# Two-layer trunk: memory attention, gated convolution, stick-breaking attention and feed-forward blocks

A Trainium2 kernel in raw Bass, and a series of changes to it. Each change is traced through the code, then its result is given.

The kernel runs two layers over 1024 tokens, with the activations held in SBUF in `x` and the weights streamed by SP through three slots of `raw`. Each fp32 operand of `three` is split into a high part, copied by ACT, and a low part, subtracted by the vector engine, so that the tensor engine's `three` adds three products per block in PSUM. Layer 0 mixes tokens with a three-tap gated convolution through `cy` and `cz`. Layer 1 uses causal attention whose weights come from sigmoids in `sig` and a reversed running product in `keep`, after `x` has been spilled to `d_x`. Every engine has its own program, and counting semaphores such as `w_used`, `evacuated` and `conv_step` order the sharing of buffers and banks between engines.

## The inputs

The reference program's inputs, by name, type and shape:

~~~text
x: float32 [1, 1024, 1024]
mem: float32 [1, 256, 1024]
w_in: float32 [2, 1024, 3584]
w_out: float32 [2, 1536, 1024]
w_mem_kv: float32 [2, 1024, 1024]
w_conv: float32 [1, 3, 1024]
w_ffn_in: float32 [2, 1024, 5632]
w_ffn_out: float32 [2, 2816, 1024]
g_mix: float32 [2, 1024]
g_mem: float32 [2, 1024]
g_ffn: float32 [2, 1024]
g_q: float32 [2, 128]
g_k: float32 [2, 128]
~~~

## The kernel

This version passes the check below. Parts that the changes do not touch are left out, as marked.

~~~python
from contextlib import ExitStack
import numpy as np
import concourse.bass as bass
from concourse import mybir
F32 = mybir.dt.float32
F32R = mybir.dt.float32r
ALU = mybir.AluOpType
ACT = mybir.ActivationFunctionType
AX_X = mybir.AxisListType.X
P = 128
SEQ, DM, LAYERS = 1024, 1024, 2
KB = DM // P
HALF = 512
NMEM, MHEADS = 256, 4
SHEAD = 64
FF = 2816
FBLK = FF // P
FGROUPS = FBLK // 2
EPS = 1e-6
UCOLS = KB * P
WSLOTS = 3
MASKED = -1.0e30
A_UNITS = 2 * MHEADS
B_UNITS = MHEADS
C_UNITS = 3 * KB
E_UNITS = 3 * (KB // 2)
F_UNITS = 6 * FGROUPS
LAYER_UNITS = B_UNITS + C_UNITS + E_UNITS + F_UNITS
UNITS = LAYERS * (A_UNITS + LAYER_UNITS)
def pack_weights(w_in, w_out, w_mem_kv, w_ffn_in, w_ffn_out):
    def cols(w, c0, k0=0, kn=KB, n=P):
        return w[k0 * P:(k0 + kn) * P, c0:c0 + n].reshape(kn, P, n).transpose(1, 0, 2).reshape(P, kn * n)
# ... lines 33 to 42 left out
        def gate_up(g, part):
            return [cols(w_ffn_in[i], part * FF + (2 * g + j) * P) for j in range(2)]
# ... lines 45 to 51 left out
def trunk(nc, xT, memT, wpack, vectors, out):
# ... lines 53 to 68 left out
    with ExitStack() as ctx:
        arena_bytes = (nc.sbuf_usable_end - nc.sbuf_base) // 32 * 32 - 64
        arena = ctx.enter_context(nc.sbuf_tensor("arena", [P, arena_bytes // 4], F32))
        arena_start = (nc.sbuf_base - arena_bytes)
        cursor = [0]
        def place(name, shape, dt, offset=None):
            size = 4 * int(np.prod(shape[1:]))
            if offset is None:
                offset = cursor[0]
                cursor[0] += (size + 31) // 32 * 32
            assert offset + size <= arena_bytes, (name, offset, size, arena_bytes)
            return nc.alloc_sbuf_tensor_at(name, shape, dt, offset=arena_start + offset)
        def sem(name):
            return ctx.enter_context(nc.semaphore(name))
# ... lines 83 to 88 left out
        R = place("R", [P, SEQ], F32)
# ... lines 90 to 107 left out
        Z = cursor[0]
# ... lines 109 to 120 left out
        ka_lo = place("ka_lo", [P, MHEADS * NMEM], F32R, Z + 44 * K1)
        va_hi = place("va_hi", [P, 2, MHEADS * P], F32R, Z + 48 * K1)
        va_lo = place("va_lo", [P, 2, MHEADS * P], F32R, Z + 52 * K1)
        msq = place("msq", [P, KB, NMEM], F32, Z + 56 * K1)
        mr = place("mr", [P, NMEM], F32, Z + 64 * K1)
        mrt = place("mrt", [P, NMEM], F32, Z + 65 * K1)
        mask_f = place("mask_f", [P, 2 * P], F32, Z + 66 * K1)
        q_hi = place("q_hi", [P, 2, SEQ], F32R, Z)
        q_lo = place("q_lo", [P, 2, SEQ], F32R, Z + 8 * K1)
        k_hi = place("k_hi", [P, MHEADS * NMEM], F32R, Z + 16 * K1)
        k_lo = place("k_lo", [P, MHEADS * NMEM], F32R, Z + 20 * K1)
        v_hi = place("v_hi", [P, 2, MHEADS * P], F32R, Z + 24 * K1)
        v_lo = place("v_lo", [P, 2, MHEADS * P], F32R, Z + 28 * K1)
# ... lines 134 to 167 left out
        ps = ctx.enter_context(nc.psum_tensor("ps", [P, 8, HALF], F32))
        def banks(b, n=2):
            return ps[:, b:b + n, :].rearrange("p a c -> p (a c)")
        d_kv = nc.dram_tensor("d_kv", (LAYERS, 4, P, MHEADS * NMEM), F32R, kind="Internal").ap()
        d_mo = nc.dram_tensor("d_mo", (LAYERS, 2, MHEADS, P, SEQ), F32R, kind="Internal").ap()
        d_mix = nc.dram_tensor("d_mix", (LAYERS, 2, KB, P, SEQ), F32R, kind="Internal").ap()
        d_x = nc.dram_tensor("d_x", (P, KB, SEQ), F32, kind="Internal").ap()
# ... lines 175 to 226 left out
        pT_hi_ready = sem("pT_hi_ready")
        pT_lo_ready = sem("pT_lo_ready")
        mo_full = sem("mo_full")
        mo_hi_ready = sem("mo_hi_ready")
        mo_lo_ready = sem("mo_lo_ready")
        mo_stored = sem("mo_stored")
        cy_padded = sem("cy_padded")
        conv_step = sem("conv_step")
        cm_hi_ready = sem("cm_hi_ready")
        cm_lo_ready = sem("cm_lo_ready")
        cm_stored = sem("cm_stored")
        x_spilled = sem("x_spilled")
        x_back = sem("x_back")
# ... lines 240 to 266 left out
        def fp(ap):
            return ap.bitcast(F32)
# ... lines 269 to 272 left out
        def split_count(nu, m, h):
            return 2 * KB * nu + (2 * m + h if nu == 2 else KB * h + m) + 1
        def split_order(nu):
            return [(m, h) for m in range(KB) for h in range(2)] if nu == 2 else \
                   [(m, h) for h in range(2) for m in range(KB)]
        CHUNKS_BEFORE = [sum(j % 4 + 1 for j in range(it)) for it in range(9)]
        ITEMS, ROWS, CHUNKS = 8, 16, CHUNKS_BEFORE[8]
        ln = slice(0, HALF), slice(HALF, SEQ)
        @block.sync
        def _(sp):
            sp.dma_start(mem[:], memT).then_inc(mem_in, 16)
            for name, src in vectors:
                dst = {"gain": gain, "taps": taps, "g_heads": g_heads}[name]
                sp.dma_start(dst[:], src).then_inc(consts_in, 16)
            for s in range(WSLOTS):
                sp.dma_start(raw[:, s, :], wpack[s]).then_inc(raw_landed[s], 16)
            for h in range(2):
                sp.dma_start(x[:, :, ln[h]], xT[:, :, ln[h]]).then_inc(x_in, 16)
            with sp.Fori(1, UNITS // WSLOTS) as i:
                for s in range(WSLOTS):
                    sp.wait_ge(w_lo_ready, i * WSLOTS + (s + 1 - WSLOTS))
                    sp.dma_start(raw[:, s, :], wpack[bass.ds(i * WSLOTS + s, 1)].rearrange("a p c -> (a p) c")
                                 ).then_inc(raw_landed[s], 16)
            v_end = base["end", LAYERS - 1][2] - 2 * KB
            for m in range(KB):
                sp.wait_ge(evacuated, v_end + 2 * m + 2)
                sp.dma_start(out[:, m, :], x[:, m, :]).then_inc(out_stored, 16)
            sp.wait_ge(out_stored, 16 * KB)
        @block.gpsimd
        def _(pool):
            pool.memset(ident[:], 0.0).then_inc(ident_steps, 1)
            pool.memset(mask_f[:], MASKED).then_inc(ident_steps, 1)
            pool.memset(mean_all[:], 1.0 / DM).then_inc(consts_made, 1)
            pool.memset(mean_head[:], 1.0 / P).then_inc(consts_made, 1)
            pool.wait_ge(ident_steps, 2)
            pool.affine_select(out=ident[:], in_=ident[:], compare_op=ALU.not_equal, fill=1.0, base=0,
                               pattern=[[-1, P]], channel_multiplier=1).then_inc(ident_steps, 1)
            pool.affine_select(out=mask_f[:], in_=mask_f[:], compare_op=ALU.is_ge,
                               fill=0.0, base=0, pattern=[[1, 2 * P]], channel_multiplier=-1
                               ).then_inc(ident_steps, 1)
            for i in range(LAYERS):
                pool.wait_ge(ka_lo_ready, i + 1)
                pool.wait_ge(evacuated, base["A", i][2] + A_UNITS)
                for n, t in enumerate((ka_hi, ka_lo)):
# ... lines 317 to 326 left out
            for i in range(LAYERS):
                if i > 0:
                    pool.wait_ge(evacuated, base["end", i - 1][2])
                for n, t in enumerate((k_hi, k_lo)):
                    pool.dma_start(t[:], d_kv[i, n]).then_inc(kv_loaded, 16)
# ... lines 332 to 341 left out
                if i % 2 == 0:
                    with pool.Fori(0, KB) as b:
                        pool.wait_ge(cm_lo_ready, b + 1)
                        for n, t in enumerate((cm_hi, cm_lo)):
                            pool.dma_start(d_mix[i, n, bass.ds(b, 1)].rearrange("a p c -> (a p) c"), t[:]
                                           ).then_inc(cm_stored, 16)
                    pool.wait_ge(w_used, base["E", i][0])
                    pool.wait_ge(mo_stored, 32 * MHEADS * (i + 1))
                    pool.wait_ge(cm_stored, 32 * KB)
                    fetch_mixed(i)
                else:
                    def weigh(row, par, r, t):
                        n = 2 * P * (t + 1)
                        pool.wait_ge(scanned, row + 1)
                        pool.wait_ge(sig_ready, row + 1)
                        pool.tensor_tensor(sig[:, par, r, 0:n - 1], sig[:, par, r, 0:n - 1],
                                           keep[:, par, r, 1:n], ALU.mult).then_inc(a_ready, 1)
                    def pair(hp, last):
                        for it in range(ITEMS):
                            if not (last and it == ITEMS - 1):
                                for r in range(2):
                                    weigh(hp * ROWS + (2 * (it + 1) + r), (it + 1) % 2, r, (it + 1) % 4)
                            rows = slice(it // 4 * SHEAD, (it // 4 + 1) * SHEAD)
                            toks = slice(it % 4 * 2 * P, (it % 4 + 1) * 2 * P)
                            pool.wait_ge(so_lo_ready, hp * ITEMS + (it + 1))
                            for n, t in enumerate((so_hi, so_lo)):
                                pool.dma_start(d_mix[i, n, bass.ds(hp, 1), rows, toks].rearrange("a p c -> (a p) c"),
                                               t[rows, it % 2, :]).then_inc(so_stored[it % 2], 16)
# ... lines 370 to 376 left out
                    for p in range(2):
                        pool.wait_ge(so_stored[p], 32 * ITEMS // 2 * KB)
                    fetch_mixed(i)
                    pool.wait_ge(pv_done, CHUNKS * KB)
                    pool.dma_start(x[:], d_x).then_inc(x_back, 16)
        @block.scalar
        def _(act):
            def prep(u, more=0, rounds=0):
                s = u % WSLOTS
                if u >= UNITS:
                    return
                act.wait_ge(raw_landed[s], rounds * 16 + (u // WSLOTS + 1) * 16)
                if u >= WSLOTS:
                    act.wait_ge(w_used, more + (u - WSLOTS + 1))
                act.activation(w_hi[:, s, :], raw[:, s, :], ACT.Copy).then_inc(w_hi_ready, 1)
            def split(nu, m, h):
                i, g = nu // 2, 2 * (nu % 2)
                if nu == 0:
                    act.wait_ge(x_in, 32)
                elif nu == 2:
                    act.wait_ge(evacuated, base["end", 0][2] - 2 * KB + 2 * m + h + 1)
                else:
                    act.wait_ge(evacuated, base["F", i][2])
                act.activation(xg_hi[:, m, ln[h]], x[:, m, ln[h]], ACT.Copy, scale=gain[:, g, i, m:m + 1]
                               ).then_inc(xg_hi_ready, 1)
            def squares_and_root(nu, u0):
# ... lines 403 to 407 left out
                prep(u0 + 2)
                prep(u0 + 3)
                act.wait_ge(stat_full, 2 * nu + 2)
                act.activation(rtmp[:], banks(4), ACT.Sqrt, bias=eps[:, 0:1]).then_inc(root_ready, 1)
            act.wait_ge(ident_steps, 4)
            act.activation(ident_r[:], ident[:], ACT.Copy).then_inc(consts_made, 1)
            act.activation(mask_r[:], mask_f[:], ACT.Copy).then_inc(consts_made, 1)
            prep(0)
            prep(1)
            act.wait_ge(mem_in, 16)
            act.activation(msq[:], mem[:], ACT.Square).then_inc(msq_ready, 1)
            act.wait_ge(mstat_full, 1)
            act.wait_ge(eps_made, 1)
            act.activation(mrt[:], ps[:, 4, 0:NMEM], ACT.Sqrt, bias=eps[:, 0:1]).then_inc(mroot_ready, 1)
            act.wait_ge(consts_in, 48)
            for i in range(LAYERS):
# ... lines 424 to 427 left out
                for m in range(KB):
                    act.activation(mg_hi[:, m, :], mem[:, m, :], ACT.Copy, scale=gain[:, 1, i, m:m + 1]
                                   ).then_inc(mg_hi_ready, 1)
                for n in range(MHEADS):
# ... lines 432 to 444 left out
                act.wait_ge(kn_ready, i + 1)
                act.activation(ka_hi[:], kn[:], ACT.Copy).then_inc(ka_hi_ready, 1)
            for m, h in split_order(0):
                split(0, m, h)
            for i in range(LAYERS):
# ... lines 450 to 453 left out
                def query(h):
                    hd = MHEADS * i + h
                    act.wait_ge(evacuated, v0 + 2 * h + 2)
                    if h >= 2:
                        act.wait_ge(scores_full, 2 * (hd - 1))
                    act.activation(q_hi[:, h % 2, :], qf[:], ACT.Copy).then_inc(q_hi_ready, 1)
                    act.activation(qsq[:], qf[:], ACT.Square).then_inc(qsq_ready, 1)
                    act.wait_ge(rqv_ready, hd + 1)
                    act.activation(rq_s[:], rq_v[:], ACT.Sqrt).then_inc(rqs_ready, 1)
                def attend(h):
                    for half in range(2):
                        hd = MHEADS * i + h
                        n = 2 * hd + half
                        act.wait_ge(nbias_ready, n + 1)
                        if n > 0:
                            act.wait_ge(pT_full, n)
                        for j in range(4):
                            act.activation(prob[:, j, :], banks(4)[:, j * NMEM:(j + 1) * NMEM], ACT.Exp,
                                           bias=nbias[:, j:j + 1],
                                           scale=rq[:, h % 2, 4 * half + j:4 * half + j + 1],
                                           accum_out=psums[:, j:j + 1]).then_inc(exp_done, 1)
                        act.wait_ge(pT_full, n + 1)
                        if n > 0:
                            act.wait_ge(mo_full, n)
                        act.activation(pT_hi[:].rearrange("p a c -> p (a c)"), banks(6), ACT.Copy
                                       ).then_inc(pT_hi_ready, 1)
                        act.wait_ge(mo_full, n + 1)
                        if half == 0 and hd > 0:
                            act.wait_ge(mo_stored, 32 * hd)
                        act.activation(mo_hi[:, ln[half]], ps[:, 2, :], ACT.Copy).then_inc(mo_hi_ready, 1)
                query(0)
                prep(u0 + 4)
# ... lines 486 to 492 left out
                attend(3)
                u0, f0, v0 = base["C", i]
                if i % 2 == 0:
                    with act.Fori(0, KB) as b:
                        for j in range(3):
                            prep(u0 + j + 2, b * 3, b)
                        act.wait_ge(conv_step, b * 5 + 5)
                        act.wait_ge(cm_stored, b * 32)
                        act.activation(cm_hi[:], cz[:], ACT.Copy).then_inc(cm_hi_ready, 1)
                else:
                    def sigmoids(row, par, r, t):
                        n = 2 * P * (t + 1)
                        act.wait_ge(z_full, row + 1)
                        z = banks(2 * r)[:, 0:n]
                        act.activation(keep[:, par, r, 0:n], z, ACT.Sigmoid, scale=-1.0).then_inc(keep_ready, 1)
                        act.activation(sig[:, par, r, 0:n], z, ACT.Sigmoid).then_inc(sig_ready, 1)
                    def project(hp, to, piece):
                        if piece in (1, 3):
                            act.wait_ge(evacuated, hp * 6 + (v0 + piece + 1))
                            dst = (sq_hi, sk_hi)[piece // 2]
                            act.activation(dst[:, to, :], tf[:], ACT.Copy).then_inc(sqk_hi_ready, 1)
                        if piece >= 6:
                            act.wait_ge(vT_full, hp * 2 + (piece - 5))
                            dst = sv[:, to, 4 * (piece - 6):4 * (piece - 5), :, 0:SHEAD]
                            act.activation(dst, ps[:, 7, :].rearrange("p (b h c) -> p b h c", b=4, h=2), ACT.Copy
                                           ).then_inc(vT_hi_ready, 1)
                    def pair(hp, par, last, first=False):
                        for it in range(ITEMS):
                            t, hh = it % 4, it // 4
                            if not last and it % 2 == 1 and it < 6:
                                prep(u0 + 3 + 2 + it // 2, hp * 3, hp)
                            if not (last and it == ITEMS - 1):
                                for r in range(2):
                                    sigmoids(hp * ROWS + (2 * (it + 1) + r), (it + 1) % 2, r, (it + 1) % 4)
                            if not last:
                                project(hp + 1, 1 - par, it)
                            for c in range(t + 1):
                                n = CHUNKS_BEFORE[it] + c
                                act.wait_ge(aT_full, hp * CHUNKS + (n + 1))
                                if not (first and n < 2):
                                    act.wait_ge(pv_done, hp * CHUNKS + (n - 1))
                                act.activation(aT_hi[:, n % 2].rearrange("p a c -> p (a c)"), ps[:, 4 + n % 2, :],
                                               ACT.Copy).then_inc(aT_hi_ready, 1)
                            rows = slice(hh * SHEAD, (hh + 1) * SHEAD)
                            act.wait_ge(pv_done, hp * CHUNKS + CHUNKS_BEFORE[it + 1])
                            act.wait_ge(o_sum_ready, hp * ITEMS + it)
                            act.activation(o_low[rows, :], ps[SHEAD:P, 6, 0:2 * P], ACT.Copy
                                           ).then_inc(o_low_ready, 1)
                            act.wait_ge(o_sum_ready, hp * ITEMS + (it + 1))
                            if not (first and it < 2):
                                act.wait_ge(so_stored[it % 2], hp * (16 * ITEMS) + 32 * (it // 2))
                            act.activation(so_hi[rows, it % 2, :], o_sum[rows, :], ACT.Copy
                                           ).then_inc(so_hi_ready, 1)
                    for piece in range(ITEMS):
                        if piece % 2 == 1 and piece < 6:
                            prep(u0 + 2 + piece // 2)
                        project(0, 0, piece)
                    act.wait_ge(x_spilled, 16)
                    for r in range(2):
# ... lines 552 to 569 left out
                def products(blocks):
                    for blk in range(2):
                        act.wait_ge(prod_ready, blocks + (blk + 1))
                        act.activation(act_hi[:, blk, :], up[:, blk, :], ACT.Copy).then_inc(act_hi_ready, 1)
                silu(0, a0, v0 + 2)
                silu(1, a0, v0 + 4)
# ... lines 576 to 578 left out
                with act.Fori(0, FGROUPS - 1) as g:
# ... lines 580 to 583 left out
                    silu(1, None, v + 4)
                    for j in (4, 5, 6, 7):
                        prep(n + j, g * 6, g * 2)
                    products(g * 2 + (a0 + 2))
                prep(base["end", i][0])
                if i + 1 < LAYERS:
                    for m, h in split_order(nu + 1):
                        split(nu + 1, m, h)
                    prep(base["end", i][0] + 1)
        @block.vector
        def _(dve):
            def prep(u, more=0, rounds=0):
                s = u % WSLOTS
                if u >= UNITS:
                    return
                dve.wait_ge(w_hi_ready, more + (u + 1))
                dve.tensor_tensor(w_lo[:, s, :], raw[:, s, :], fp(w_hi[:, s, :]), ALU.subtract
                                  ).then_inc(w_lo_ready, 1)
            def split(nu, m, h):
                i, g = nu // 2, 2 * (nu % 2)
                dve.wait_ge(xg_hi_ready, split_count(nu, m, h))
                dve.scalar_tensor_tensor(xg_lo[:, m, ln[h]], x[:, m, ln[h]], gain[:, g, i, m:m + 1],
                                         fp(xg_hi[:, m, ln[h]]), ALU.mult, ALU.subtract).then_inc(xg_lo_ready, 1)
# ... lines 607 to 622 left out
            def scaled(dst, b, h):
                dve.tensor_tensor(dst, ps[:, b, :], R[:, ln[h]], ALU.mult).then_inc(evacuated, 1)
# ... lines 625 to 667 left out
            for i in range(LAYERS):
# ... lines 669 to 700 left out
                def attend(h):
                    for half in range(2):
                        n = 2 * (MHEADS * i + h) + half
                        dve.wait_ge(scores_full, n + 1)
                        if n > 0:
                            dve.wait_ge(nbias_ready, n)
                        dve.tensor_reduce(smax[:], banks(4).rearrange("p (j c) -> p j c", j=4), AX_X, ALU.max
                                          ).then_inc(max_ready, 1)
                        dve.wait_ge(max_ready, n + 1)
                        if n > 0:
                            dve.wait_ge(exp_done, 4 * n)
                        dve.scalar_tensor_tensor(nbias[:], smax[:], -1.0, rq[:, h % 2, 4 * half:4 * half + 4],
                                                 ALU.mult, ALU.mult).then_inc(nbias_ready, 1)
                        dve.wait_ge(exp_done, 4 * n + 4)
                        if n > 0:
                            dve.wait_ge(prob_ready, n)
                        dve.reciprocal(rsums[:], psums[:]).then_inc(rsum_ready, 1)
                        dve.wait_ge(rsum_ready, n + 1)
                        dve.tensor_tensor(prob[:], prob[:], rsums[:].unsqueeze(2).to_broadcast([P, 4, NMEM]),
                                          ALU.mult).then_inc(prob_ready, 1)
                        dve.wait_ge(pT_hi_ready, n + 1)
                        dve.tensor_tensor(pT_lo[:].rearrange("p a c -> p (a c)"), banks(6),
                                          fp(pT_hi[:].rearrange("p a c -> p (a c)")), ALU.subtract
                                          ).then_inc(pT_lo_ready, 1)
                        dve.wait_ge(mo_hi_ready, n + 1)
                        dve.tensor_tensor(mo_lo[:, ln[half]], ps[:, 2, :], fp(mo_hi[:, ln[half]]), ALU.subtract
                                          ).then_inc(mo_lo_ready, 1)
# ... lines 728 to 733 left out
                attend(1)
                query(3)
                attend(2)
                attend(3)
                u0, f0, v0 = base["C", i]
                if i % 2 == 0:
                    dve.memset(cy[:, 0:2], 0.0).then_inc(cy_padded, 1)
                    dve.wait_ge(cy_padded, 1)
                    with dve.Fori(0, KB) as b:
                        dve.wait_ge(conv_step, b * 5)
                        for j, dst in enumerate((cb, cc, cu)):
                            prep(u0 + j + 2, b * 3)
                            for h in range(2):
                                if h == 0:
                                    dve.wait_ge(bank_full, b * 3 + (f0 + j + 1))
                                else:
                                    dve.wait_ge(w_used, b * 3 + (u0 + j + 1))
                                scaled(dst[:, ln[h]], 2 * j + h, h)
                        dve.wait_ge(evacuated, b * 6 + (v0 + 6))
                        dve.tensor_tensor(cy[:, 2:], cu[:], cc[:], ALU.mult).then_inc(conv_step, 1)
                        dve.wait_ge(conv_step, b * 5 + 1)
                        dve.wait_ge(cm_lo_ready, b)
                        dve.tensor_scalar(cz[:], cy[:, 2:], taps[:, 2, bass.ds(b, 1)], None, ALU.mult
                                          ).then_inc(conv_step, 1)
                        for j in (1, 0):
                            dve.wait_ge(conv_step, b * 5 + (3 - j))
                            dve.scalar_tensor_tensor(cz[:], cy[:, j:j + SEQ], taps[:, j, bass.ds(b, 1)], cz[:],
                                                     ALU.mult, ALU.add).then_inc(conv_step, 1)
                        dve.wait_ge(conv_step, b * 5 + 4)
                        dve.tensor_tensor(cz[:], cz[:], cb[:], ALU.mult).then_inc(conv_step, 1)
                        dve.wait_ge(cm_hi_ready, b + 1)
                        dve.tensor_tensor(cm_lo[:], cz[:], fp(cm_hi[:]), ALU.subtract).then_inc(cm_lo_ready, 1)
                else:
                    def scan(row, par, r, t):
                        n = 2 * P * (t + 1)
                        dve.wait_ge(keep_ready, row + 1)
                        k = keep[:, par, r, 0:n][:, ::-1]
                        dve.tensor_tensor_scan(k, k, k, 1.0, ALU.mult, ALU.bypass).then_inc(scanned, 1)
                    def project(hp, to, piece):
                        if piece < 6:
                            part, h = piece // 2, piece % 2
                            if h == 0:
                                dve.wait_ge(bank_full, hp * 3 + (f0 + part + 1))
                                if part > 0:
                                    dve.wait_ge(sqk_lo_ready, hp * 2 + part)
                            else:
                                dve.wait_ge(w_used, hp * 3 + (u0 + part + 1))
                            if part == 0:
                                dve.scalar_tensor_tensor(tf[:, ln[h]], ps[:, 7, :], float(SHEAD) ** -0.5,
                                                         R[:, ln[h]], ALU.mult, ALU.mult).then_inc(evacuated, 1)
                            else:
                                scaled(tf[:, ln[h]], 7, h)
                        if piece in (1, 3):
                            hi, lo = ((sq_hi, sq_lo), (sk_hi, sk_lo))[piece // 2]
                            dve.wait_ge(sqk_hi_ready, hp * 2 + (piece // 2 + 1))
                            dve.tensor_tensor(lo[:, to, :], tf[:], fp(hi[:, to, :]), ALU.subtract
                                              ).then_inc(sqk_lo_ready, 1)
                        if piece >= 6:
                            blocks = slice(4 * (piece - 6), 4 * (piece - 5))
                            dve.wait_ge(vT_hi_ready, hp * 2 + (piece - 5))
                            dve.tensor_tensor(sv[:, to, blocks, :, SHEAD:], ps[:, 7, :].rearrange(
                                "p (b h c) -> p b h c", b=4, h=2), fp(sv[:, to, blocks, :, 0:SHEAD]), ALU.subtract
                                              ).then_inc(vT_lo_ready, 1)
                    def pair(hp, par, last):
                        for it in range(ITEMS):
                            t, hh = it % 4, it // 4
                            if not last and it % 2 == 1 and it < 6:
                                prep(u0 + 3 + 2 + it // 2, hp * 3)
                            if not (last and it == ITEMS - 1):
                                for r in range(2):
                                    scan(hp * ROWS + (2 * (it + 1) + r), (it + 1) % 2, r, (it + 1) % 4)
                            if not last:
                                project(hp + 1, 1 - par, it)
                            for c in range(t + 1):
                                n = CHUNKS_BEFORE[it] + c
                                dve.wait_ge(aT_hi_ready, hp * CHUNKS + (n + 1))
                                dve.tensor_tensor(aT_lo[:, n % 2].rearrange("p a c -> p (a c)"), ps[:, 4 + n % 2, :],
                                                  fp(aT_hi[:, n % 2].rearrange("p a c -> p (a c)")), ALU.subtract
                                                  ).then_inc(aT_lo_ready, 1)
                            rows = slice(hh * SHEAD, (hh + 1) * SHEAD)
                            dve.wait_ge(o_low_ready, hp * ITEMS + (it + 1))
                            dve.wait_ge(so_lo_ready, hp * ITEMS + it)
                            dve.tensor_tensor(o_sum[rows, :], ps[0:SHEAD, 6, 0:2 * P], o_low[rows, :], ALU.add
                                              ).then_inc(o_sum_ready, 1)
                            dve.wait_ge(so_hi_ready, hp * ITEMS + (it + 1))
                            dve.tensor_tensor(so_lo[rows, it % 2, :], o_sum[rows, :], fp(so_hi[rows, it % 2, :]),
                                              ALU.subtract).then_inc(so_lo_ready, 1)
                    for piece in range(ITEMS):
                        if piece % 2 == 1 and piece < 6:
                            prep(u0 + 2 + piece // 2)
                        project(0, 0, piece)
                    for r in range(2):
                        scan(r, 0, r, 0)
                    pair(0, 0, False)
                    with dve.Fori(0, KB // 2 - 1) as d:
                        pair(d * 2 + 1, 1, False)
                        pair(d * 2 + 2, 0, False)
                    pair(KB - 1, 1, True)
                u0, f0, v0 = base["E", i]
                if i % 2 == 1:
# ... lines 834 to 864 left out
                def down(f, u, v, j0, after=None):
                    dve.wait_ge(evacuated, v)
                    for n in range(2 * KB):
                        m, h = n // 2, n % 2
                        if n < 2 * KB - 1:
                            dve.wait_ge(bank_full, f + (n + 1))
                        else:
                            dve.wait_ge(w_used, u)
                        dve.tensor_tensor(x[:, m, ln[h]], x[:, m, ln[h]], ps[:, (j0 + n) % 8, :], ALU.add
                                          ).then_inc(evacuated, 1)
                        if after and h == 1 and m > 0:
                            after(m - 1)
                    if after:
                        after(KB - 1)
# ... lines 879 to 886 left out
                with dve.Fori(0, FGROUPS - 1) as g:
# ... lines 888 to 900 left out
                    fill(up, 1, f + 19, more + (n + 6), 24)
                    product(0, b, v + 22)
                    product(1, b, v + 24)
                ue, fe, ve = base["end", i]
                prep(ue)
                if i + 1 < LAYERS:
                    down(fe - 15, ue, ve - 16, 2, after=lambda m: [split(nu + 1, m, h) for h in range(2)])
                    prep(ue + 1)
                else:
                    down(fe - 15, ue, ve - 16, 2)
        @block.tensor
        def _(pe):
            def three(out, whi, wlo, mhi, mlo, start, stop):
                pe.matmul(out, whi, mhi, start=start, stop=False)
                pe.matmul(out, whi, mlo, start=False, stop=False)
                return pe.matmul(out, wlo, mhi, start=False, stop=stop)
            def unit(u, more, bank_of, waits, full, first=None):
                s = u % WSLOTS
                pe.wait_ge(w_lo_ready, more + (u + 1))
                for h in range(2):
                    if waits[h] is not None:
                        pe.wait_ge(evacuated, waits[h])
                    for k in range(KB):
                        if first is not None:
                            pe.wait_ge(xg_lo_ready, split_count(first, k, h))
                        c = slice(k * P, (k + 1) * P)
                        last = three(ps[:, bank_of(h), :], w_hi[:, s, c], w_lo[:, s, c],
                                     xg_hi[:, k, ln[h]], xg_lo[:, k, ln[h]], k == 0, k == KB - 1)
                    last.then_inc(bank_full if h == 0 else w_used, 1)
            def norm(nu):
                pe.wait_ge(acc_added, KB * (nu + 1))
                for h in range(2):
                    pe.matmul(ps[:, 4 + h, :], mean_all[:], acc[:, ln[h]], start=True, stop=True
                              ).then_inc(stat_full, 1)
            pe.wait_ge(consts_made, 4)
            pe.wait_ge(msq_ready, 1)
            for k in range(KB):
# ... lines 938 to 974 left out
            for i in range(LAYERS):
# ... lines 976 to 1048 left out
                else:
                    def z(row, par, p0, r, t, first):
                        if not first:
                            pe.wait_ge(sig_ready, row - 1)
                        hd = slice(p0, p0 + SHEAD)
                        q = slice((2 * t + r) * P, (2 * t + r + 1) * P)
                        n = 2 * P * (t + 1)
                        for c in range(0, n, HALF):
                            w = min(HALF, n - c)
                            o = ps[:, 2 * r + c // HALF, :]
                            final = c + w == n
                            three(o[:, 0:w], sq_hi[hd, par, q], sq_lo[hd, par, q],
                                  sk_hi[hd, par, c:c + w], sk_lo[hd, par, c:c + w], True, not final)
                        m = (2 - r) * P
                        pe.matmul(o[:, w - m:w], ident_r[:], mask_r[:, 0:m], start=False, stop=True
                                  ).then_inc(z_full, 1)
                    def project(hp, piece):
                        if piece < 6:
                            part, h = piece // 2, piece % 2
                            s = (u0 + part) % WSLOTS
                            if h == 0:
                                pe.wait_ge(w_lo_ready, hp * 3 + (u0 + part + 1))
                            pe.wait_ge(evacuated, hp * 6 + (v0 + piece))
                            pe.wait_ge(vT_lo_ready, hp * 2)
                            for k in range(KB):
                                c = slice(k * P, (k + 1) * P)
                                last = three(ps[:, 7, :], w_hi[:, s, c], w_lo[:, s, c],
                                             xg_hi[:, k, ln[h]], xg_lo[:, k, ln[h]], k == 0, k == KB - 1)
                            last.then_inc(bank_full if h == 0 else w_used, 1)
                        else:
                            pe.wait_ge(evacuated, hp * 6 + (v0 + 6))
                            if piece == 7:
                                pe.wait_ge(vT_lo_ready, hp * 2 + 1)
                            for b in range(4):
                                tok = slice((4 * (piece - 6) + b) * P, (4 * (piece - 6) + b + 1) * P)
                                last = pe.transpose(ps[:, 7, b * P:(b + 1) * P], tf[:, tok], ident[:])
                            last.then_inc(vT_full, 1)
                    def turn(hp, it, c, par, first):
                        n = CHUNKS_BEFORE[it] + c
                        if c == 0:
                            pe.wait_ge(a_ready, hp * ROWS + (2 * it + 2))
                        if not (first and n < 2):
                            pe.wait_ge(aT_lo_ready, hp * CHUNKS + (n - 1))
                        for kk in range(2):
                            for r in range(2):
                                k = 2 * c + kk
                                last = pe.transpose(ps[:, 4 + n % 2, (2 * kk + r) * P:(2 * kk + r + 1) * P],
                                                    sig[:, it % 2, r, k * P:(k + 1) * P], ident[:])
                        last.then_inc(aT_full, 1)
                    def weighted(hp, it, c, par):
                        n, t = CHUNKS_BEFORE[it] + c, it % 4
                        pe.wait_ge(aT_lo_ready, hp * CHUNKS + (n + 1))
                        if c == 0:
                            pe.wait_ge(o_sum_ready, hp * ITEMS + it)
                        for kk in range(2):
                            v = sv[:, par, 2 * c + kk, it // 4, :]
                            o = ps[:, 6, 0:2 * P]
                            pe.matmul(o, v, aT_hi[:, n % 2, kk, :], start=(c == 0 and kk == 0), stop=False)
                            last = pe.matmul(o, v, aT_lo[:, n % 2, kk, :], start=False, stop=(c == t and kk == 1))
                        last.then_inc(pv_done, 1)
                    def pair(hp, par, last, first=False):
                        for it in range(ITEMS):
                            t = it % 4
                            if it < ITEMS - 1:
                                for r in range(2):
                                    z(hp * ROWS + (2 * (it + 1) + r), par, (it + 1) // 4 * SHEAD, r, (it + 1) % 4,
                                      False)
                            elif not last:
                                pe.wait_ge(sqk_lo_ready, hp * 2 + 4)
                                for r in range(2):
                                    z(hp * ROWS + (ROWS + r), 1 - par, 0, r, 0, False)
                            if not last:
                                project(hp + 1, it)
                            if it == 0:
                                pe.wait_ge(vT_lo_ready, hp * 2 + 2)
                            turn(hp, it, 0, par, first)
                            for c in range(t + 1):
                                if c < t:
                                    turn(hp, it, c + 1, par, first)
                                weighted(hp, it, c, par)
                    for piece in range(ITEMS):
                        project(0, piece)
                    pe.wait_ge(sqk_lo_ready, 2)
                    for r in range(2):
                        z(r, 0, 0, r, 0, True)
                    pair(0, 0, False, first=True)
                    with pe.Fori(0, KB // 2 - 1) as d:
                        pair(d * 2 + 1, 1, False)
                        pair(d * 2 + 2, 0, False)
                    pair(KB - 1, 1, True)
                u0, f0, v0 = base["E", i]
                pe.wait_ge(evacuated, v0)
                pe.wait_ge(e_early, 64 * (i + 1))
                pe.wait_ge(e_late, 32 * (i + 1))
                with pe.Fori(0, KB // 2) as pm:
# ... lines 1144 to 1155 left out
                    for a in range(2):
                        for h in range(2):
                            for k in range(MHEADS):
                                c = slice((2 * k + a) * P, (2 * k + a + 1) * P)
                                last = three(ps[:, 2 * a + h, :], w_hi[:, s, c], w_lo[:, s, c],
                                             me_hi[:, k, ln[h]], me_lo[:, k, ln[h]], False, k == MHEADS - 1)
                            last.then_inc(w_used if a == 1 and h == 1 else bank_full, 1)
                u0, f0, v0 = base["F", i]
                pe.wait_ge(evacuated, v0)
                def down(n, more, blocks, v, j0):
                    for j in range(2):
                        pe.wait_ge(w_lo_ready, more + (n + j + 1))
                    pe.wait_ge(act_lo_ready, blocks)
                    for q in range(2 * KB):
                        m, h = q // 2, q % 2
                        pe.wait_ge(evacuated, v + (q - 5))
                        for j in range(2):
                            s, c = (n + j) % WSLOTS, slice(m * P, (m + 1) * P)
                            last = three(ps[:, (j0 + q) % 8, :], w_hi[:, s, c], w_lo[:, s, c],
                                         act_hi[:, j, ln[h]], act_lo[:, j, ln[h]], j == 0, j == 1)
                        if q < 2 * KB - 1:
                            last.then_inc(bank_full, 1)
                        else:
                            last.then_inc(w_used, 2)
# ... lines 1180 to 1193 left out
def kernel(x, mem, w_in, w_out, w_mem_kv, w_conv, w_ffn_in, w_ffn_out, g_mix, g_mem, g_ffn, g_q, g_k):
    import concourse.bacc as bacc
    from concourse.bass_utils import run_bass_kernel_spmd
    def blocks(v):
        v = np.asarray(v)
        return np.ascontiguousarray(np.moveaxis(v.reshape(*v.shape[:-1], KB, P), -1, 0))
# ... lines 1200 to 1209 left out
    ap = {n: nc.dram_tensor(n, a.shape, F32, kind="ExternalInput").ap() for n, a in arrays.items()}
    out = nc.dram_tensor("out", (P, KB, SEQ), F32, kind="ExternalOutput").ap()
# ... lines 1212 to 1216 left out
~~~

## The check

Each version is built for the chip and then run in the instruction-level simulator with its race detector on. The run must end, and the outputs must be finite and agree with the reference within bounds. A version can fail by a data race (a PSUM bank conflict among them), a semaphore race, a deadlock, NaN or inf, wrong values, a read of memory that it has not written, or a refusal by the build. The simulator fills memory that was never written with NaN and refuses most reads of bytes that still belong to an earlier tile.

## Change 1, to the kernel above

This one passes the check and is taken as given; some later changes start from it.

~~~diff
--- before.py
+++ after.py
@@ -794,7 +794,7 @@
                             dve.tensor_tensor(sv[:, to, blocks, :, SHEAD:], ps[:, 7, :].rearrange(
                                 "p (b h c) -> p b h c", b=4, h=2), fp(sv[:, to, blocks, :, 0:SHEAD]), ALU.subtract
                                               ).then_inc(vT_lo_ready, 1)
-                    def pair(hp, par, last):
+                    def pair(hp, par, last, first=False):
                         for it in range(ITEMS):
                             t, hh = it % 4, it // 4
                             if not last and it % 2 == 1 and it < 6:
@@ -812,7 +812,8 @@
                                                   ).then_inc(aT_lo_ready, 1)
                             rows = slice(hh * SHEAD, (hh + 1) * SHEAD)
                             dve.wait_ge(o_low_ready, hp * ITEMS + (it + 1))
-                            dve.wait_ge(so_lo_ready, hp * ITEMS + it)
+                            if not (first and it == 0):
+                                dve.wait_ge(so_lo_ready, hp * ITEMS + it)
                             dve.tensor_tensor(o_sum[rows, :], ps[0:SHEAD, 6, 0:2 * P], o_low[rows, :], ALU.add
                                               ).then_inc(o_sum_ready, 1)
                             dve.wait_ge(so_hi_ready, hp * ITEMS + (it + 1))
~~~

## Change 2, on top of change 1

~~~diff
--- before.py
+++ after.py
@@ -230,7 +230,6 @@
         mo_hi_ready = sem("mo_hi_ready")
         mo_lo_ready = sem("mo_lo_ready")
         mo_stored = sem("mo_stored")
-        cy_padded = sem("cy_padded")
         conv_step = sem("conv_step")
         cm_hi_ready = sem("cm_hi_ready")
         cm_lo_ready = sem("cm_lo_ready")
@@ -496,9 +495,9 @@
                     with act.Fori(0, KB) as b:
                         for j in range(3):
                             prep(u0 + j + 2, b * 3, b)
-                        act.wait_ge(conv_step, b * 5 + 5)
-                        act.wait_ge(cm_stored, b * 32)
+                        act.wait_ge(conv_step, b * 5 + 6)
                         act.activation(cm_hi[:], cz[:], ACT.Copy).then_inc(cm_hi_ready, 1)
+                        act.wait_ge(cm_stored, b * 32 + 32)
                 else:
                     def sigmoids(row, par, r, t):
                         n = 2 * P * (t + 1)
@@ -535,7 +534,8 @@
                                                ACT.Copy).then_inc(aT_hi_ready, 1)
                             rows = slice(hh * SHEAD, (hh + 1) * SHEAD)
                             act.wait_ge(pv_done, hp * CHUNKS + CHUNKS_BEFORE[it + 1])
-                            act.wait_ge(o_sum_ready, hp * ITEMS + it)
+                            if not (first and it == 0):
+                                act.wait_ge(o_sum_ready, hp * ITEMS + it)
                             act.activation(o_low[rows, :], ps[SHEAD:P, 6, 0:2 * P], ACT.Copy
                                            ).then_inc(o_low_ready, 1)
                             act.wait_ge(o_sum_ready, hp * ITEMS + (it + 1))
@@ -737,10 +737,9 @@
                 attend(3)
                 u0, f0, v0 = base["C", i]
                 if i % 2 == 0:
-                    dve.memset(cy[:, 0:2], 0.0).then_inc(cy_padded, 1)
-                    dve.wait_ge(cy_padded, 1)
+                    dve.memset(cy[:, 0:2], 0.0).then_inc(conv_step, 1)
                     with dve.Fori(0, KB) as b:
-                        dve.wait_ge(conv_step, b * 5)
+                        dve.wait_ge(conv_step, b * 5 + 1)
                         for j, dst in enumerate((cb, cc, cu)):
                             prep(u0 + j + 2, b * 3)
                             for h in range(2):
@@ -763,6 +762,7 @@
                         dve.tensor_tensor(cz[:], cz[:], cb[:], ALU.mult).then_inc(conv_step, 1)
                         dve.wait_ge(cm_hi_ready, b + 1)
                         dve.tensor_tensor(cm_lo[:], cz[:], fp(cm_hi[:]), ALU.subtract).then_inc(cm_lo_ready, 1)
+                        dve.wait_ge(cm_lo_ready, b + 1)
                 else:
                     def scan(row, par, r, t):
                         n = 2 * P * (t + 1)
@@ -825,7 +825,7 @@
                         project(0, 0, piece)
                     for r in range(2):
                         scan(r, 0, r, 0)
-                    pair(0, 0, False)
+                    pair(0, 0, False, first=True)
                     with dve.Fori(0, KB // 2 - 1) as d:
                         pair(d * 2 + 1, 1, False)
                         pair(d * 2 + 2, 0, False)
@@ -1063,14 +1063,15 @@
                         m = (2 - r) * P
                         pe.matmul(o[:, w - m:w], ident_r[:], mask_r[:, 0:m], start=False, stop=True
                                   ).then_inc(z_full, 1)
-                    def project(hp, piece):
+                    def project(hp, piece, first=False):
                         if piece < 6:
                             part, h = piece // 2, piece % 2
                             s = (u0 + part) % WSLOTS
                             if h == 0:
                                 pe.wait_ge(w_lo_ready, hp * 3 + (u0 + part + 1))
                             pe.wait_ge(evacuated, hp * 6 + (v0 + piece))
-                            pe.wait_ge(vT_lo_ready, hp * 2)
+                            if piece == 0 and not first:
+                                pe.wait_ge(vT_lo_ready, hp * 2)
                             for k in range(KB):
                                 c = slice(k * P, (k + 1) * P)
                                 last = three(ps[:, 7, :], w_hi[:, s, c], w_lo[:, s, c],
@@ -1096,10 +1097,10 @@
                                 last = pe.transpose(ps[:, 4 + n % 2, (2 * kk + r) * P:(2 * kk + r + 1) * P],
                                                     sig[:, it % 2, r, k * P:(k + 1) * P], ident[:])
                         last.then_inc(aT_full, 1)
-                    def weighted(hp, it, c, par):
+                    def weighted(hp, it, c, par, first):
                         n, t = CHUNKS_BEFORE[it] + c, it % 4
                         pe.wait_ge(aT_lo_ready, hp * CHUNKS + (n + 1))
-                        if c == 0:
+                        if c == 0 and not (first and it == 0):
                             pe.wait_ge(o_sum_ready, hp * ITEMS + it)
                         for kk in range(2):
                             v = sv[:, par, 2 * c + kk, it // 4, :]
@@ -1126,9 +1127,9 @@
                             for c in range(t + 1):
                                 if c < t:
                                     turn(hp, it, c + 1, par, first)
-                                weighted(hp, it, c, par)
+                                weighted(hp, it, c, par, first)
                     for piece in range(ITEMS):
-                        project(0, piece)
+                        project(0, piece, first=True)
                     pe.wait_ge(sqk_lo_ready, 2)
                     for r in range(2):
                         z(r, 0, 0, r, 0, True)
~~~

The `cy` memset now counts on `conv_step`, the `cm_stored` and `cm_lo_ready` waits gain or move to loop-end positions, and first-round waits are skipped. Two things are to be checked: whether each vector `conv_step` wait between the `cy` product and the last `cz` multiply counts the step it depends on, and whether `cm_hi` and `cm_lo` are rewritten only after their stores have read them.

The memset of `cy[:, 0:2]` now adds 1 to `conv_step`, and each round adds five: the `cy` product brings it to 5b+2, `tensor_scalar` to 5b+3, the two `scalar_tensor_tensor` to 5b+4 and 5b+5, the last multiply to 5b+6. The wait behind the product is still `dve.wait_ge(conv_step, b * 5 + 1)`, the count that the round's opening wait already asked for. In round 0 the memset alone satisfies it, and `dve.wait_ge(cm_lo_ready, b)` counts earlier rounds only.

The Trainium skill's page on VectorE states that consecutive DVE ops are not a safe read-after-write without a semaphore. So `tensor_scalar` reads `cy[:, 2:]` unordered against the product that writes it. The waits `b * 5 + (3 - j)` and `b * 5 + 4` are each one short for `cz` too, but come later in the round.

Pool's two stores add 32 to `cm_stored` per round. ACT waits for `b * 32 + 32` before the next `cm_hi`, and the next `cm_lo` waits for that `cm_hi_ready`. This place holds; the race is on `cy`.

Verdict: it fails with a data race.

Result: the version failed with a data race.

~~~text
RaceCondition: Single-core race (core 0)
READ(cy_108) without proper synchronization with prior op WRITE(cy_108) which is DVE instruction #191, but this READ is only synchronized with DVE instructions through #190.
Prior Instruction I-2821 : DVE TensorTensor wait:S[evacuated]>=R[DVE_tmp_2818] out=[dt.float32@cy_108_set+2:[[1026, 128], [1, 1024]]] in=[dt.float32@cu_107_set:[[1024, 128], [1, 1024]], dt.float32@cc_106_set:[[1024, 128], [1, 1024]]] op=AluOpType.mult  update:S[conv_step]++1
[cut]
~~~

## Change 3, to the kernel above

~~~diff
--- before.py
+++ after.py
@@ -124,7 +124,6 @@
         msq = place("msq", [P, KB, NMEM], F32, Z + 56 * K1)
         mr = place("mr", [P, NMEM], F32, Z + 64 * K1)
         mrt = place("mrt", [P, NMEM], F32, Z + 65 * K1)
-        mask_f = place("mask_f", [P, 2 * P], F32, Z + 66 * K1)
         q_hi = place("q_hi", [P, 2, SEQ], F32R, Z)
         q_lo = place("q_lo", [P, 2, SEQ], F32R, Z + 8 * K1)
         k_hi = place("k_hi", [P, MHEADS * NMEM], F32R, Z + 16 * K1)
@@ -301,13 +300,13 @@
         @block.gpsimd
         def _(pool):
             pool.memset(ident[:], 0.0).then_inc(ident_steps, 1)
-            pool.memset(mask_f[:], MASKED).then_inc(ident_steps, 1)
+            pool.memset(keep[:, 0, 0, 0:2 * P], MASKED).then_inc(ident_steps, 1)
             pool.memset(mean_all[:], 1.0 / DM).then_inc(consts_made, 1)
             pool.memset(mean_head[:], 1.0 / P).then_inc(consts_made, 1)
             pool.wait_ge(ident_steps, 2)
             pool.affine_select(out=ident[:], in_=ident[:], compare_op=ALU.not_equal, fill=1.0, base=0,
                                pattern=[[-1, P]], channel_multiplier=1).then_inc(ident_steps, 1)
-            pool.affine_select(out=mask_f[:], in_=mask_f[:], compare_op=ALU.is_ge,
+            pool.affine_select(out=keep[:, 0, 0, 0:2 * P], in_=keep[:, 0, 0, 0:2 * P], compare_op=ALU.is_ge,
                                fill=0.0, base=0, pattern=[[1, 2 * P]], channel_multiplier=-1
                                ).then_inc(ident_steps, 1)
             for i in range(LAYERS):
@@ -411,7 +410,7 @@
                 act.activation(rtmp[:], banks(4), ACT.Sqrt, bias=eps[:, 0:1]).then_inc(root_ready, 1)
             act.wait_ge(ident_steps, 4)
             act.activation(ident_r[:], ident[:], ACT.Copy).then_inc(consts_made, 1)
-            act.activation(mask_r[:], mask_f[:], ACT.Copy).then_inc(consts_made, 1)
+            act.activation(mask_r[:], keep[:, 0, 0, 0:2 * P], ACT.Copy).then_inc(consts_made, 1)
             prep(0)
             prep(1)
             act.wait_ge(mem_in, 16)
@@ -587,9 +586,9 @@
                     products(g * 2 + (a0 + 2))
                 prep(base["end", i][0])
                 if i + 1 < LAYERS:
+                    prep(base["end", i][0] + 1)
                     for m, h in split_order(nu + 1):
                         split(nu + 1, m, h)
-                    prep(base["end", i][0] + 1)
         @block.vector
         def _(dve):
             def prep(u, more=0, rounds=0):
@@ -904,8 +903,8 @@
                 ue, fe, ve = base["end", i]
                 prep(ue)
                 if i + 1 < LAYERS:
+                    prep(ue + 1)
                     down(fe - 15, ue, ve - 16, 2, after=lambda m: [split(nu + 1, m, h) for h in range(2)])
-                    prep(ue + 1)
                 else:
                     down(fe - 15, ue, ve - 16, 2)
         @block.tensor
~~~

The mask is built in a slice of `keep` instead of `mask_f`, and `prep` of the next layer's second unit moves ahead of `split` and `down`. Two things are to be checked: whether that slice of `keep` stays untouched until `mask_r` is copied, and whether the `w_used` count which the moved `prep` needs can be reached before the vector engine's `down` runs.

`keep` is indexed by two `par`, two `r` and up to 1024 columns, which `place` counts at four bytes each, so 16 KiB per partition, and `sig` likewise: together the 32 KiB of `x`. ACT waits `act.wait_ge(x_spilled, 16)` before the attention whose `sigmoids` fill them, and Pool reloads `x[:]` only after `pool.wait_ge(pv_done, CHUNKS * KB)`. That `x` is put away for just this time shows that they occupy its bytes. At the start SP issues `sp.dma_start(x[:, :, ln[h]], xT[:, :, ln[h]])` with no wait before it, and the two loads fill all of `x`. ACT reads the mask slice once `ident_steps` reaches 4. Nothing orders the load behind that read, so it races with the `mask_r` copy.

With `ue` for `base["end", i][0]`, the moved `prep` makes ACT wait for `w_used` of ue-1. The layer's last `down` lifts it from ue-2 to ue at q = 15, behind `evacuated` of v+10. Those counts come from the vector engine's `down`, now queued behind its own `prep(ue + 1)`, which waits for ACT's `w_hi_ready`. That circle is a second fault, a deadlock closing at the end of layer 0; the load of `x` comes first.

Verdict: it fails with a data race.

Result: the version failed with a data race.

~~~text
RaceCondition: Single-core race (core 0)
WRITE(x_49) without proper synchronization with prior op READ(keep_111) which is Activation instruction #2, but this WRITE is only synchronized with Activation instructions through #0. The current op is SDMA packets on HWDGE queue of SP (qSPDynamicHW) engines 0,1,2,3,4,5,6,7,8,9,10,11,12,13,14,15 (#7 on engine 0).
Prior Instruction I-570 : ACT Activation out=[dt.float32r@mask_r_58_set:[[256, 128], [1, 256]]] in=[dt.float32@keep_111_set:[[4096, 128], [1, 256]], 0, 1, 0] func=ActivationFunctionType.Copy  update:S[consts_made]++1
[cut]
~~~

## Change 4, on top of change 1

~~~diff
--- before.py
+++ after.py
@@ -230,7 +230,6 @@
         mo_hi_ready = sem("mo_hi_ready")
         mo_lo_ready = sem("mo_lo_ready")
         mo_stored = sem("mo_stored")
-        cy_padded = sem("cy_padded")
         conv_step = sem("conv_step")
         cm_hi_ready = sem("cm_hi_ready")
         cm_lo_ready = sem("cm_lo_ready")
@@ -737,10 +736,9 @@
                 attend(3)
                 u0, f0, v0 = base["C", i]
                 if i % 2 == 0:
-                    dve.memset(cy[:, 0:2], 0.0).then_inc(cy_padded, 1)
-                    dve.wait_ge(cy_padded, 1)
+                    dve.memset(cy[:, 0:2], 0.0).then_inc(conv_step, 1)
                     with dve.Fori(0, KB) as b:
-                        dve.wait_ge(conv_step, b * 5)
+                        dve.wait_ge(conv_step, b * 5 + 1)
                         for j, dst in enumerate((cb, cc, cu)):
                             prep(u0 + j + 2, b * 3)
                             for h in range(2):
@@ -751,18 +749,18 @@
                                 scaled(dst[:, ln[h]], 2 * j + h, h)
                         dve.wait_ge(evacuated, b * 6 + (v0 + 6))
                         dve.tensor_tensor(cy[:, 2:], cu[:], cc[:], ALU.mult).then_inc(conv_step, 1)
-                        dve.wait_ge(conv_step, b * 5 + 1)
-                        dve.wait_ge(cm_lo_ready, b)
+                        dve.wait_ge(conv_step, b * 5 + 2)
                         dve.tensor_scalar(cz[:], cy[:, 2:], taps[:, 2, bass.ds(b, 1)], None, ALU.mult
                                           ).then_inc(conv_step, 1)
                         for j in (1, 0):
-                            dve.wait_ge(conv_step, b * 5 + (3 - j))
+                            dve.wait_ge(conv_step, b * 5 + (4 - j))
                             dve.scalar_tensor_tensor(cz[:], cy[:, j:j + SEQ], taps[:, j, bass.ds(b, 1)], cz[:],
                                                      ALU.mult, ALU.add).then_inc(conv_step, 1)
-                        dve.wait_ge(conv_step, b * 5 + 4)
+                        dve.wait_ge(conv_step, b * 5 + 5)
                         dve.tensor_tensor(cz[:], cz[:], cb[:], ALU.mult).then_inc(conv_step, 1)
                         dve.wait_ge(cm_hi_ready, b + 1)
                         dve.tensor_tensor(cm_lo[:], cz[:], fp(cm_hi[:]), ALU.subtract).then_inc(cm_lo_ready, 1)
+                        dve.wait_ge(cm_lo_ready, b + 1)
                 else:
                     def scan(row, par, r, t):
                         n = 2 * P * (t + 1)
@@ -825,7 +823,7 @@
                         project(0, 0, piece)
                     for r in range(2):
                         scan(r, 0, r, 0)
-                    pair(0, 0, False)
+                    pair(0, 0, False, first=True)
                     with dve.Fori(0, KB // 2 - 1) as d:
                         pair(d * 2 + 1, 1, False)
                         pair(d * 2 + 2, 0, False)
@@ -1063,14 +1061,15 @@
                         m = (2 - r) * P
                         pe.matmul(o[:, w - m:w], ident_r[:], mask_r[:, 0:m], start=False, stop=True
                                   ).then_inc(z_full, 1)
-                    def project(hp, piece):
+                    def project(hp, piece, first=False):
                         if piece < 6:
                             part, h = piece // 2, piece % 2
                             s = (u0 + part) % WSLOTS
                             if h == 0:
                                 pe.wait_ge(w_lo_ready, hp * 3 + (u0 + part + 1))
                             pe.wait_ge(evacuated, hp * 6 + (v0 + piece))
-                            pe.wait_ge(vT_lo_ready, hp * 2)
+                            if piece == 0 and not first:
+                                pe.wait_ge(vT_lo_ready, hp * 2)
                             for k in range(KB):
                                 c = slice(k * P, (k + 1) * P)
                                 last = three(ps[:, 7, :], w_hi[:, s, c], w_lo[:, s, c],
@@ -1096,10 +1095,10 @@
                                 last = pe.transpose(ps[:, 4 + n % 2, (2 * kk + r) * P:(2 * kk + r + 1) * P],
                                                     sig[:, it % 2, r, k * P:(k + 1) * P], ident[:])
                         last.then_inc(aT_full, 1)
-                    def weighted(hp, it, c, par):
+                    def weighted(hp, it, c, par, first):
                         n, t = CHUNKS_BEFORE[it] + c, it % 4
                         pe.wait_ge(aT_lo_ready, hp * CHUNKS + (n + 1))
-                        if c == 0:
+                        if c == 0 and not (first and it == 0):
                             pe.wait_ge(o_sum_ready, hp * ITEMS + it)
                         for kk in range(2):
                             v = sv[:, par, 2 * c + kk, it // 4, :]
@@ -1126,9 +1125,9 @@
                             for c in range(t + 1):
                                 if c < t:
                                     turn(hp, it, c + 1, par, first)
-                                weighted(hp, it, c, par)
+                                weighted(hp, it, c, par, first)
                     for piece in range(ITEMS):
-                        project(0, piece)
+                        project(0, piece, first=True)
                     pe.wait_ge(sqk_lo_ready, 2)
                     for r in range(2):
                         z(r, 0, 0, r, 0, True)
~~~

The `cy` memset counts on `conv_step` with the vector waits renumbered, the `cm_lo_ready` wait moves to the loop's end, and several first-round waits are skipped. Two things are to be checked: whether ACT's `conv_step` wait of `b * 5 + 5` covers the last multiply into `cz` before `cm_hi` is copied, and whether `cz` is rewritten only after the `cm_lo` subtraction has read it.

The memset gives `conv_step` its first count, and each round gives five: the `cy` product reaches 5b+2, `tensor_scalar` 5b+3, the two `scalar_tensor_tensor` 5b+4 and 5b+5, and `dve.tensor_tensor(cz[:], cz[:], cb[:], ALU.mult)` 5b+6. The vector engine's own waits, `b * 5 + 2`, `b * 5 + (4 - j)` and `b * 5 + 5`, follow this numbering. ACT's line does not: `act.wait_ge(conv_step, b * 5 + 5)` is met when the j = 0 tap is done. Its other wait, `act.wait_ge(cm_stored, b * 32)`, concerns earlier stores and is zero in round 0. So ACT copies `cz` into `cm_hi` while the multiply by `cb` may still be writing it, a race on `cz` in the first round.

The next write of `cz` is the following round's `tensor_scalar`. Before it stands `dve.wait_ge(cm_lo_ready, b + 1)` at the loop's end, and `cm_lo_ready` rises once per round, at the subtraction. That subtraction waited for `cm_hi_ready` of `b + 1`, so ACT's read is covered as well. The rewriting of `cz` is ordered; the read by ACT is not.

Verdict: it fails with a data race.

Result: the version failed with a data race.

~~~text
RaceCondition: Single-core race (core 0)
READ(cz_109) without proper synchronization with prior op WRITE(cz_109) which is DVE instruction #195, but this READ is only synchronized with DVE instructions through #194.
Prior Instruction I-2852 : DVE TensorTensor wait:S[conv_step]>=R[DVE_tmp_2849] out=[dt.float32@cz_109_set:[[1024, 128], [1, 1024]]] in=[dt.float32@cz_109_set:[[1024, 128], [1, 1024]], dt.float32@cb_105_set:[[1024, 128], [1, 1024]]] op=AluOpType.mult  update:S[conv_step]++1
Current Instruction I-888 : ACT Activation wait:S[cm_stored]>=R[Activation_tmp_885] out=[dt.float32r@cm_hi_110_set:[[1024, 128], [1, 1024]]] in=[dt.float32@cz_109_set:[[1024, 128], [1, 1024]], 0, 1, 0] func=ActivationFunctionType.Copy  update:S[cm_hi_ready]++1
~~~

## Change 5, to the kernel above

~~~diff
--- before.py
+++ after.py
@@ -1062,14 +1062,15 @@
                         m = (2 - r) * P
                         pe.matmul(o[:, w - m:w], ident_r[:], mask_r[:, 0:m], start=False, stop=True
                                   ).then_inc(z_full, 1)
-                    def project(hp, piece):
+                    def project(hp, piece, first=False):
                         if piece < 6:
                             part, h = piece // 2, piece % 2
                             s = (u0 + part) % WSLOTS
                             if h == 0:
                                 pe.wait_ge(w_lo_ready, hp * 3 + (u0 + part + 1))
                             pe.wait_ge(evacuated, hp * 6 + (v0 + piece))
-                            pe.wait_ge(vT_lo_ready, hp * 2)
+                            if piece == 0 and not first:
+                                pe.wait_ge(vT_lo_ready, hp * 2)
                             for k in range(KB):
                                 c = slice(k * P, (k + 1) * P)
                                 last = three(ps[:, 7, :], w_hi[:, s, c], w_lo[:, s, c],
~~~

The tensor engine's `project` gains a `first` argument, False by default, and its wait for `hp * 2` on `vT_lo_ready` now stands at piece 0 alone instead of at pieces 0 to 5. Two things are to be checked: whether the piece 0 wait keeps pieces 1 to 5 from overwriting PSUM bank 7 before the previous `sv` subtraction has read it, and whether every `hp` runs piece 0 before its other pieces.

Bank 7 takes all eight pieces of a `project`. Pieces 6 and 7 are transposes, which ACT copies and the vector engine then subtracts into `sv`, adding one to `vT_lo_ready` each, after `vT_hi_ready` has shown ACT's copy done. Two counts per `hp` make `hp * 2` the total of all earlier pairs, so the piece 0 wait covers both engines' last reads of the bank. The count never falls, and the tensor engine's waits stand in its own program. Matmuls there start and complete in program order, as the Trainium skill's TensorE page states, so pieces 1 to 5 write behind that wait. Among themselves they wait for `evacuated` of `hp * 6 + (v0 + piece)`, one count per piece read out.

The opening loop runs `project(0, piece)` for pieces 0 to 7. No call passes `first`, so piece 0 keeps its wait there, for a count of 0. Each `pair` that is not last calls `project(hp + 1, it)` with `it` from 0 to 7, and the pairs 0 to 6 give `hp` 1 to 7 exactly once, piece 0 first. Both places hold.

Verdict: it passes the check.

Result: the version passed the check.
